# A change to a kernel

A Trainium2 kernel in raw Bass for eight cores. Each change is traced through the code before it is run; then its result is given, and at the end why.

## The inputs

From the reference program:

~~~python
D_MODEL = 1024
BATCH = 8
SEQ = 2048
DEPTH = 1
DEC_BATCH = 128
DEC_SEQ = 8
D_MIX = D_MODEL
D_A = D_MIX // 2
D_B = D_MIX - D_A
HEAD_A = 128
H_A = D_A // HEAD_A
DK = HEAD_A
DV = HEAD_A
HEAD_B = 128
H_B = D_B // HEAD_B
CHUNK_A = 64
CHUNK_B = 128
D_IN = 4 * D_A + 3 * D_B
EPS = 1e-6
def setup_inputs(seed: int = 0) -> dict:
    key = jax.random.key(seed)
    ks = jax.random.split(key, 14)
    f32 = jnp.float32
    x_prompt = jax.random.normal(ks[0], (BATCH, SEQ, D_MODEL), f32)
    x_sample = jax.random.normal(ks[1], (DEC_BATCH, DEC_SEQ, D_MODEL), f32)
    state_hgrn = 0.3 * jax.random.normal(ks[2], (DEPTH, DEC_BATCH, H_A, DK, DV), f32)
    norm_g = 1.0 + 0.02 * jax.random.normal(ks[3], (DEPTH, D_MODEL), f32)
    w_in = jax.random.normal(ks[4], (DEPTH, D_MODEL, D_IN), f32) * D_MODEL ** -0.5
    lb_logits = 0.5 * jax.random.normal(ks[5], (DEPTH + 1, D_A), f32)
    hgrn_norm_g = 1.0 + 0.02 * jax.random.normal(ks[6], (DEPTH, D_A), f32)
    sgu_ln_g = 1.0 + 0.02 * jax.random.normal(ks[7], (DEPTH, D_B), f32)
    sgu_ln_b = 0.02 * jax.random.normal(ks[8], (DEPTH, D_B), f32)
    w_s = jax.random.normal(ks[9], (DEPTH, H_B, CHUNK_B, CHUNK_B), f32) * CHUNK_B ** -0.5
    b_s = 1.0 + 0.1 * jax.random.normal(ks[10], (DEPTH, H_B, CHUNK_B), f32)
    w_out = jax.random.normal(ks[11], (DEPTH, D_MIX, D_MODEL), f32) * D_MIX ** -0.5
    final_norm_g = 1.0 + 0.02 * jax.random.normal(ks[12], (D_MODEL,), f32)
    return {"x_prompt": x_prompt, "x_sample": x_sample, "state_hgrn": state_hgrn,
            "norm_g": norm_g, "w_in": w_in, "lb_logits": lb_logits,
            "hgrn_norm_g": hgrn_norm_g, "sgu_ln_g": sgu_ln_g, "sgu_ln_b": sgu_ln_b,
            "w_s": w_s, "b_s": b_s, "w_out": w_out, "final_norm_g": final_norm_g}
~~~

## The kernel

This version passes the check below. Parts that the changes do not touch are left out, as marked.

~~~python
import numpy as np
import ml_dtypes
from contextlib import ExitStack
import concourse.bass as bass
import concourse.mybir as mybir
from concourse.bass_utils import run_bass_kernel_spmd
F32 = mybir.dt.float32
BF16 = mybir.dt.bfloat16
U8 = mybir.dt.uint8
AF = mybir.ActivationFunctionType
ALU = mybir.AluOpType
EPS = 1e-6
# ... lines 13 to 16 left out
D = 1024
DIN = 3584
# ... lines 19 to 23 left out
SI = 2
# ... lines 25 to 27 left out
class Waits:
# ... lines 29 to 31 left out
    def wait_ge(self, sem, value):
        if value > self.met.get(sem, 0):
            self.met[sem] = value
            self.e.wait_ge(sem, value)
def hs(h):
    return slice(128 * h, 128 * h + 128)
def f2(a):
    return a.rearrange("p h t -> p (h t)")
# ... lines 40 to 43 left out
def build_nc():
    nc = bass.Bass("TRN2", target_bir_lowering=False)
    def din(name, shape, dt=F32):
        return nc.dram_tensor(name, list(shape), dt, kind="ExternalInput").ap()
    def dout(name, shape, dt=F32):
        return nc.dram_tensor(name, list(shape), dt, kind="ExternalOutput").ap()
# ... lines 50 to 75 stand in the diff
    ss_o = dout("ss_o", [16, 4, 128, 128])
    vp_o = dout("vp_o", [128, 512])
    vs_o = dout("vs_o", [128, 512])
    def x_rows(i):
        n = TILE_N[i]
        return xs if i == SI else xp[128 * n:128 * n + 128, :]
    def y_rows(i):
        n = TILE_N[i]
        return ys if i == SI else yp[128 * n:128 * n + 128, :]
    with ExitStack() as es:
        def sb(name, shape, dt=F32):
            return es.enter_context(nc.sbuf_tensor(name, list(shape), dt))
        def sbn(n, name, shape, dt=F32):
            return [sb("%s%d" % (name, k), shape, dt) for k in range(n)]
        def sem(name):
            return es.enter_context(nc.semaphore(name))
        banks = [es.enter_context(nc.psum_tensor("bank%d" % k, [128, 512], F32)) for k in range(8)]
        w_in_sb = sb("w_in_sb", [128, 8, DIN], BF16)
        w_out_sb = sb("w_out_sb", [128, 8, D], BF16)
        xin = sbn(2, "xin", [128, D])
# ... lines 96 to 98 left out
        Tt = sb("Tt", [128, 4, 256])
        kk = sb("kk", [128, 4, 256], BF16)
        bb = sb("bb", [128, 4, 256])
# ... lines 102 to 115 left out
        gv = sbn(2, "gv", [128, 512])
# ... lines 117 to 119 left out
        mhalf = sb("mhalf", [128, 4])
        sTm = sbn(3, "sTm", [128, 512], BF16)
# ... lines 122 to 130 left out
        res = sbn(2, "res", [128, D])
        ssx = sbn(2, "ssx", [128, 1])
        rsx = sbn(2, "rsx", [128, 1])
        ssf = sbn(2, "ssf", [128, 1])
# ... lines 135 to 152 stand in the diff
        ones1 = sb("ones1", [1, 128])
        WcTb = sb("WcTb", [128, 512], BF16)
        WbdTb = sb("WbdTb", [128, 512], BF16)
        C_P = sb("C_P", [128, 512])
        C_S = sb("C_S", [128, 512])
        s0buf = sbn(3, "s0buf", [128, 512])
        s0b = sbn(2, "s0b", [128, 512], BF16)
        KhTm = sbn(2, "KhTm", [128, 512], BF16)
# ... lines 161 to 172 stand in the diff
               s0buf[0][:], s0buf[1][:], s0buf[2][:],
               f32view(Qt[1], "p h t -> p (h t)"), f32view(Kt[1], "p h t -> p (h t)"), f32view(Kh[1], "p h t -> p (h t)"),
               f32view(sza[1], "p h t -> p (h t)"), f32view(gu[1], "p h t -> p (h t)"), f32view(szb[1], "p h t -> p (h t)"),
# ... lines 176 to 190 stand in the diff
        a_F, a_Q, a_ZA, a_ZB, a_U, a_V, v_I = (sem(n) for n in ("a_F", "a_Q", "a_ZA", "a_ZB", "a_U", "a_V", "v_I"))
        v_kk, a_ln, v_scan, v_rcol, a_ercol, v_E, a_dcol, a_en, a_ep, v_dcS, g_Q, g_K, g_Kh = (sem(n) for n in (
            "v_kk", "a_ln", "v_scan", "v_rcol", "a_ercol", "v_E", "a_dcol", "a_en", "a_ep", "v_dcS", "g_Q", "g_K", "g_Kh"))
        v_bn, g_vpow, v_vrs, a_vhat, a_vout, v_vout = (sem(n) for n in ("v_bn", "g_vpow", "v_vrs", "a_vhat", "a_vout", "v_vout"))
        t_sc, v_sTm, t_kT, v_KhT, v_Spb, t_o, t_u, v_S = (sem(n) for n in ("t_sc", "v_sTm", "t_kT", "v_KhT", "v_Spb", "t_o", "t_u", "v_S"))
        a_osq, v_rso, g_rso, v_on, t_m, v_t1, g_Pm, g_mixB = (sem(n) for n in ("a_osq", "v_rso", "g_rso", "v_on", "t_m", "v_t1", "g_Pm", "g_mixB"))
        t_onT, v_mixA, t_out, v_res, a_fsq, v_rsf, g_rsf, a_fsc, g_y = (sem(n) for n in (
            "t_onT", "v_mixA", "t_out", "v_res", "a_fsq", "v_rsf", "g_rsf", "a_fsc", "g_y"))
        a_s0b, v_KhTm, t_q, t_uq, v_snew, a_oT, t_oT = (sem(n) for n in ("a_s0b", "v_KhTm", "t_q", "t_uq", "v_snew", "a_oT", "t_oT"))
# ... lines 200 to 204 left out
        def tensor(e):
            w = Waits(e)
            freed = {}
            turn = [0]
            def take(bank):
                if bank in freed:
                    w.wait_ge(*freed[bank])
            def proj_bank(key):
                bk = turn[0] % 3
                turn[0] += 1
                bank_of[key] = bk
# ... lines 216 to 245 stand in the diff
                    mm = e.transpose(pb[:, hs(c)], xn[:, hs(c)], idb[:])
                mm.then_inc(t_xT, 1)
                freed[bk] = (v_hT, i + 1)
            def feat(g, r, bp, full, read):
                n = tok(r)
                bk = proj_bank((g, r, bp))
# ... lines 252 to 256 left out
                for bl in range(2):
                    col = 512 * g + 128 * (2 * bp + bl)
                    for c in range(8):
                        mm = e.matmul(banks[bk][:, bl * n:(bl + 1) * n], w_in_sb[:, c, col:col + 128], hT[r % 2][:, c, 0:n],
                                      start=(c == 0), stop=(c == 7))
                mm.then_inc(full, 1)
                freed[bk] = (read, 2 * r + bp + 1)
            def rows(g, i, full, read):
                r, j = ROUND_OF[i]
                bk = proj_bank((g, i))
# ... lines 267 to 270 left out
                for c in range(8):
                    mm = e.matmul(banks[bk][:], hT[r % 2][:, c, 128 * j:128 * j + 128], w_in_sb[:, c, 512 * g:512 * g + 512],
# ... lines 273 to 275 left out
            def scores(i):
# ... lines 277 to 281 left out
                for h in range(4):
                    e.matmul(banks[3][0:64, hs(h)], Kv[:, h, t0:t0 + 64], Qv[:, h, t0:t0 + 128], start=True, stop=True)
                    mm = e.matmul(banks[3][64:128, 128 * h + 64:128 * h + 128], Kv[:, h, t0 + 64:t0 + 128],
# ... lines 285 to 291 left out
                for h in range(4):
                    mm = e.transpose(pb[:, hs(h)], Khv[:, h, t0:t0 + 128], idb[:])
                mm.then_inc(t_kT, 1)
                freed[5] = (v_KhT, i + 1)
            def o_u(i):
# ... lines 297 to 303 left out
                for h in range(4):
                    e.matmul(banks[ob][:, hs(h)], Qv[:, h, 128 * j:128 * j + 128], Spb[i % 2][:, hs(h)], start=True, stop=False)
                    mm = e.matmul(banks[ob][:, hs(h)], sTm[i % 2][:, hs(h)], Vt[i % 4][:, hs(h)], start=False, stop=True)
                mm.then_inc(t_o, 1)
# ... lines 308 to 310 left out
                for h in range(4):
                    mm = e.matmul(banks[5][:, hs(h)], KhT[i % 2][:, hs(h)], Vt[i % 4][:, hs(h)], start=True, stop=True)
                mm.then_inc(t_u, 1)
                freed[5] = (v_S, oset(i))
            def o_sample():
                take(4)
                w.wait_ge(v_sTm, SI + 1)
                w.wait_ge(v_I, SI + 1)
                for h in range(4):
                    e.matmul(banks[4][:, hs(h)], Vt[SI][:, hs(h)], sTm[2][:, hs(h)], start=(h == 0), stop=False, skip_group_check=True)
            def state_q(q):
                Qv = fm(Qt[SR], 128)
                w.wait_ge(a_s0b, q + 1)
                for h in range(4):
                    mm = e.matmul(banks[4][:, 128 * h + 8 * q:128 * h + 8 * q + 8], s0b[q % 2][:, hs(h)], Qv[:, h, 8 * q:8 * q + 8],
                                  start=False, stop=(q == 15 and h == 3), skip_group_check=True)
                mm.then_inc(t_q, 1)
                bk = 5 if q % 2 == 0 else 3
                take(bk)
                w.wait_ge(v_KhTm, q + 1)
                for h in range(4):
                    mm = e.matmul(banks[bk][:, hs(h)], KhTm[q % 2][:, hs(h)], Vt[SI][:, hs(h)], start=True, stop=True)
                mm.then_inc(t_uq, 1)
# ... lines 334 to 339 stand in the diff
                freed[4] = (v_on, SI + 1)
            def mix(i):
                Wb = WbdTb if i == SI else WcTb
                take(3)
                w.wait_ge(a_vhat, i + 1)
                for h in range(4):
                    mm = e.matmul(banks[3][:, hs(h)], vhat[i % 4][:, hs(h)], Wb[:, hs(h)], start=True, stop=True)
                mm.then_inc(t_m, 1)
                freed[3] = (v_t1, i + 1)
            def onT(i):
# ... lines 350 to 352 left out
                for h in range(4):
                    mm = e.transpose(pb[:, hs(h)], on[i % 2][:, hs(h)], idb[:])
                mm.then_inc(t_onT, 1)
                freed[7] = (v_mixA, i + 1)
            def out(i, hf):
                bk = 7 if hf == 0 else 3
# ... lines 359 to 363 left out
                for c in range(8):
                    mm = e.matmul(banks[bk][:], mixT[i % 2][:, c, :], w_out_sb[:, c, 512 * hf:512 * hf + 512], start=(c == 0), stop=(c == 7))
                mm.then_inc(t_out, 1)
                freed[bk] = (v_res, 2 * i + hf + 1)
            def F(r, bp):
                feat(G_F, r, bp, t_F, a_F)
            def Q(r, bp):
                feat(G_Q, r, bp, t_Q, a_Q)
            def ZA(r, bp):
                feat(G_ZA, r, bp, t_ZA, a_ZA)
            def ZB(r, bp):
                feat(G_ZB, r, bp, t_ZB, a_ZB)
            def U(r, bp):
                feat(G_U, r, bp, t_U, a_U)
            def V(i):
# ... lines 379 to 387 stand in the diff
            F(2, 0), onT(1), F(2, 1), scores(2), Q(2, 0), out(1, 0), Q(2, 1), o_sample(), state_q(0), ZA(2, 0), out(1, 1), xT(5)
            ZA(2, 1), state_q(1), ZB(2, 0), ZB(2, 1), state_q(2), U(2, 0), U(2, 1), state_q(3), xT(6), V(3)
# ... lines 390 to 412 left out
        def scalar(e):
            w = Waits(e)
            def cast(gi):
                for c in range(0, 8, 2):
                    k = 8 * gi + c
# ... lines 418 to 424 stand in the diff
                        e.activation(w_out_sb[:, c, 512 * hf:512 * hf + 512], wst[k % NSLOT], AF.Copy).then_inc(a_cast, 1)
            def xsq(i):
                w.wait_ge(d_xin[i % 2], 16 * (i // 2 + 1))
                w.wait_ge(t_xT, i)
                e.activation(xn[:], xin[i % 2][:], AF.Square, accum_out=ssx[i % 2][:]).then_inc(a_xsq, 1)
            def src(key, n):
                return banks[bank_of[key]][:, 0:2 * n]
            def F(r, bp):
                w.wait_ge(t_F, 2 * r + bp + 1)
                w.wait_ge(v_scan, r)
                e.activation(half(Tt, tok(r), bp), src((G_F, r, bp), tok(r)), AF.Tanh, scale=0.5).then_inc(a_F, 1)
            def ln(r):
                Tv = fm(Tt, tok(r))
                w.wait_ge(v_kk, r + 1)
                for h in range(4):
                    op = e.activation(Tv[:, h, :], Tv[:, h, :], AF.Ln, scale=lncol[:, h, 0:1], bias=lncol[:, h, 1:2])
                op.then_inc(a_ln, 1)
            def Q(r, bp):
                w.wait_ge(t_Q, 2 * r + bp + 1)
                w.wait_ge(g_Q, r)
                e.activation(half(qs, tok(r), bp), src((G_Q, r, bp), tok(r)), AF.Silu).then_inc(a_Q, 1)
            def ZA(r, bp):
                w.wait_ge(t_ZA, 2 * r + bp + 1)
                w.wait_ge(v_cast, NCAST if r == 1 else 0)
                if r >= 2:
                    w.wait_ge(v_mixA, TILES[r - 2][-1] + 1)
                e.activation(half(sza[r % 2], tok(r), bp), src((G_ZA, r, bp), tok(r)), AF.Silu).then_inc(a_ZA, 1)
            def ZB(r, bp):
                w.wait_ge(t_ZB, 2 * r + bp + 1)
                if r >= 2:
                    w.wait_ge(g_Pm, TILES[r - 2][-1] + 1)
                e.activation(half(szb[r % 2], tok(r), bp), src((G_ZB, r, bp), tok(r)), AF.Silu).then_inc(a_ZB, 1)
# ... lines 457 to 475 left out
            def U(r, bp):
                w.wait_ge(t_U, 2 * r + bp + 1)
                e.activation(half(gu[r % 2], tok(r), bp), src((G_U, r, bp), tok(r)), AF.Gelu_apprx_tanh).then_inc(a_U, 1)
# ... lines 479 to 483 left out
            def vh(i):
# ... lines 485 to 487 left out
                e.activation(vhat[i % 4][:], gv[i % 2][:], AF.Identity, scale=vrs[i % 2][:, 0:1], bias=vrs[i % 2][:, 1:2]).then_inc(a_vhat, 1)
                if i in (SI, NT_ALL - 1):
                    w.wait_ge(a_vhat, i + 1)
                    e.activation(gv[i % 2][:], gv[i % 2][:], AF.Identity, scale=vrs[i % 2][:, 0:1], bias=vrs[i % 2][:, 1:2]).then_inc(a_vout, 1)
# ... lines 492 to 502 left out
            def s0c(q):
# ... lines 504 to 506 left out
                e.activation(s0b[q % 2][:], s0buf[q % 3][:], AF.Copy).then_inc(a_s0b, 1)
            def oT():
                w.wait_ge(t_q, 16)
                w.wait_ge(d_so[1], 16 * 5)
                e.activation(oT_sb[:], banks[4][:], AF.Copy).then_inc(a_oT, 1)
            def fsq(i):
                w.wait_ge(v_res, 2 * i + 2)
                w.wait_ge(t_out, 2 * i + 2)
                e.activation(mixT[i % 2][:].rearrange("p c t -> p (c t)"), res[i % 2][:], AF.Square, accum_out=ssf[i % 2][:]).then_inc(a_fsq, 1)
# ... lines 516 to 529 stand in the diff
            U(1, 0), U(1, 1), gvv(2), vh(2), osq(1), fsq(0), fsc(0)
            F(2, 0), F(2, 1), xsq(5), ln(2), Q(2, 0), Q(2, 1), s0c(0), ZA(2, 0), ZA(2, 1), s0c(1), ZB(2, 0), fsq(1), xsq(6), ZB(2, 1), s0c(2)
            exps(2), U(2, 0), fsc(1), U(2, 1), s0c(3), gvv(3)
# ... lines 533 to 541 left out
            for r in range(3, NR):
# ... lines 543 to 545 left out
                F(r, 0), F(r, 1)
                if r + 1 < NR:
                    xsq(TILES[r + 1][0])
                ln(r), Q(r, 0), Q(r, 1), ZA(r, 0), ZA(r, 1), ZB(r, 0)
                if r + 1 < NR:
                    xsq(TILES[r + 1][1])
                ZB(r, 1), exps(r), U(r, 0), U(r, 1), osq(a), gvv(c), fsq(z), vh(c), gvv(d), fsc(z), vh(d), osq(b), fsq(a), fsc(a)
            z, (a, b) = TILES[NR - 2][-1], TILES[NR - 1]
# ... lines 554 to 561 stand in the diff
                e.tensor_scalar(lncol[:, :, 2], lncol[:, :, 1], 0.25, -0.25, ALU.mult, ALU.add).then_inc(v_lb, 1)
# ... lines 563 to 579 stand in the diff
                    w.wait_ge(d_w[k % NSLOT], 16 * (k // NSLOT + 1))
                    if gi < 7:
                        g = W_ORDER[gi]
                        e.tensor_scalar(w_in_sb[:, c, 512 * g:512 * g + 512], wst[k % NSLOT], ngc[:, c:c + 1], None, ALU.mult).then_inc(v_cast, 1)
                    else:
                        hf = gi - 7
                        e.tensor_copy(w_out_sb[:, c, 512 * hf:512 * hf + 512], wst[k % NSLOT]).then_inc(v_cast, 1)
            def xT(i):
                r, j = ROUND_OF[i]
                w.wait_ge(t_xT, i + 1)
                pb = banks[bank_of[("xT", i)]][:].bitcast(BF16)
                e.tensor_copy(hT[r % 2][:, :, 128 * j:128 * j + 128], pb.rearrange("p (c t) -> p c t", c=8)).then_inc(v_hT, 1)
            def kks(r):
                Tv, kv = fm(Tt, tok(r)), fm(kk, tok(r))
                w.wait_ge(a_F, 2 * r + 2)
                w.wait_ge(g_K, r)
                w.wait_ge(v_lb, 5)
                for h in range(4):
                    op = e.tensor_scalar(kv[:, h, :], Tv[:, h, :], lncol[:, h, 2:3], lncol[:, h, 3:4], ALU.mult, ALU.add)
                op.then_inc(v_kk, 1)
# ... lines 600 to 607 stand in the diff
                    e.tensor_copy(rcol[:], bb4[:, :, :, 63]).then_inc(v_rcol, 1)
# ... lines 609 to 615 stand in the diff
                w.wait_ge(v_rcol, k)
                w.wait_ge(g_Kh, r)
                bb4 = bb[:].rearrange("p h (j t) -> p h j t", j=2)
                E4 = E1[:].rearrange("p h (j t) -> p h j t", j=2)
                e.tensor_tensor(E4, bb4, rcol[:].unsqueeze(3).to_broadcast([128, 4, 2, 128]), ALU.subtract).then_inc(v_E, 1)
# ... lines 621 to 624 left out
            def bn(i):
                w.wait_ge(a_V, i + 1)
                e.bn_stats(stat[i % 2][:], gv[i % 2][:]).then_inc(v_bn, 1)
# ... lines 628 to 634 left out
                e.tensor_scalar(vrs[i % 2][:, 0:1], mv[i % 2][:, 1:2], EPS, None, ALU.add).then_inc(v_bn, 1)
            def vr(i):
                w.wait_ge(g_vpow, i + 1)
                e.scalar_tensor_tensor(vrs[i % 2][:, 1:2], mv[i % 2][:, 0:1], -1.0, vrs[i % 2][:, 0:1], ALU.mult, ALU.mult).then_inc(v_vrs, 1)
            def vout(i):
                k = 1 if i == SI else 2
                w.wait_ge(a_vout, k)
                e.tensor_tensor(gv[i % 2][:], gv[i % 2][:], g_bc[:], ALU.mult).then_inc(v_vout, 1)
                w.wait_ge(v_vout, 2 * k - 1)
                e.tensor_tensor(gv[i % 2][:], gv[i % 2][:], b_bc[:], ALU.add).then_inc(v_vout, 1)
            def I(i):
                w.wait_ge(t_I, i + 1)
                if i >= 4 and i - 4 != SI:
                    w.wait_ge(t_u, oset(i - 4))
                if i - 4 == SI:
                    w.wait_ge(t_uq, 16)
# ... lines 651 to 660 stand in the diff
                if i - 2 == SI:
                    w.wait_ge(v_KhTm, 16)
                e.tensor_copy(KhT[i % 2][:], banks[5][:, 256:512].bitcast(BF16)).then_inc(v_KhT, 1)
# ... lines 664 to 670 stand in the diff
                    w.wait_ge(t_o, oset(i) - 2)
                e.tensor_tensor(Spb[i % 2][:].rearrange("k (h v) -> k h v", h=4), Sst[:].rearrange("k (h v) -> k h v", h=4),
                                ercol[r % 2][:, :, j:j + 1].to_broadcast([128, 4, 128]), ALU.mult).then_inc(v_Spb, 1)
# ... lines 674 to 681 left out
            def khm(q):
                w.wait_ge(v_KhT, SI + 1)
                if q >= 2:
                    w.wait_ge(t_uq, q - 1)
                e.tensor_scalar(KhTm[q % 2][:], KhT[SI % 2][:], mcol[:, q:q + 1], None, ALU.mult).then_inc(v_KhTm, 1)
            def snew(q):
                bk = 5 if q % 2 == 0 else 3
# ... lines 689 to 691 left out
                for h in range(4):
                    e.scalar_tensor_tensor(s0buf[q % 3][:, hs(h)], s0buf[q % 3][:, hs(h)], dcolS[:, h, q:q + 1], banks[bk][:, hs(h)],
                                           ALU.mult, ALU.add).then_inc(v_snew, 1)
            def rs(i):
                w.wait_ge(a_osq, i + 1)
                e.tensor_scalar(rso[i % 2][:], sso[i % 2][:], 1.0 / 128, EPS, ALU.mult, ALU.add).then_inc(v_rso, 1)
            def onn(i):
                ob = 4 if i % 2 == 0 else 6
                w.wait_ge(g_rso, i + 1)
                e.tensor_tensor(on[i % 2][:].rearrange("t (h v) -> t h v", h=4), banks[ob][:].rearrange("t (h v) -> t h v", h=4),
                                rso[i % 2][:].unsqueeze(2).to_broadcast([128, 4, 128]), ALU.mult).then_inc(v_on, 1)
            def t1f(i):
                Cc = C_S if i == SI else C_P
                w.wait_ge(t_m, i + 1)
                w.wait_ge(a_cS, 1)
# ... lines 707 to 722 left out
            def add(i, hf):
                bk = 7 if hf == 0 else 3
# ... lines 725 to 727 left out
                    w.wait_ge(d_y[i % 2], 16 * (i // 2))
                e.tensor_tensor(res[i % 2][:, 512 * hf:512 * hf + 512], banks[bk][:], xres[i % 2][:, 512 * hf:512 * hf + 512], ALU.add).then_inc(v_res, 1)
# ... lines 730 to 737 stand in the diff
            mixA(1), sc(2), kks(2), add(1, 0), khm(0), snew(0), scan(2), add(1, 1), xT(5), khm(1), snew(1), rf(1), khm(2), snew(2), E(2)
            khm(3), snew(3), xT(6), khm(4), snew(4), bn(3), khm(5), snew(5), vr(3), khm(6), snew(6), khm(7), snew(7), khm(8), snew(8), bn(4)
# ... lines 740 to 742 left out
            rs(2), onn(2), t1f(2)
# ... lines 744 to 760 left out
        def gpsimd(e):
            w = Waits(e)
            def xnn(i):
                w.wait_ge(a_xsq, i + 1)
                e.tensor_scalar(rsx[i % 2][:], ssx[i % 2][:], 1.0 / D, EPS, ALU.mult, ALU.add).then_inc(g_xn, 1)
                w.wait_ge(g_xn, 3 * i + 1)
                e.tensor_tensor(rsx[i % 2][:], rsx[i % 2][:], mhalf[:, 0:1], ALU.pow).then_inc(g_xn, 1)
                w.wait_ge(g_xn, 3 * i + 2)
                e.tensor_scalar(xn[:], xin[i % 2][:], rsx[i % 2][:], 1.0, ALU.mult, ALU.mult).then_inc(g_xn, 1)
            def qkh(r):
                n, G = (128, 8) if r == SR else (256, 128)
                Qv, Kv, Khv = fm(Qt[r % 2], n), fm(Kt[r % 2], n), fm(Kh[r % 2], n)
                E1v, bv = fm(E1, n), fm(bb, n)
                w.wait_ge(a_Q, 2 * r + 2)
                w.wait_ge(a_ep, r + 1)
                if r == SR:
                    w.wait_ge(a_cast, NCAST)
                    w.wait_ge(v_cast, NCAST)
                elif r >= 2:
                    z = TILES[r - 2][-1]
                    if r - 2 == SR:
                        w.wait_ge(t_q, 16)
                    else:
                        w.wait_ge(t_o, oset(z))
                e.tensor_tensor(f2(Qv), f2(fm(qs, n)), f2(E1v), ALU.mult).then_inc(g_Q, 1)
                w.wait_ge(v_kk, r + 1)
                w.wait_ge(a_en, r + 1)
                e.tensor_tensor(f2(Kv), f2(fm(kk, n)), f2(bv), ALU.mult).then_inc(g_K, 1)
                if r == SR:
                    w.wait_ge(v_dcS, 1)
                w.wait_ge(g_K, r + 1)
                e.tensor_tensor(Khv.rearrange("p h (j t) -> p h j t", t=G), Kv.rearrange("p h (j t) -> p h j t", t=G),
                                E1v.rearrange("p h (j t) -> p h j t", t=G)[:, :, :, G - 1:G].to_broadcast([128, 4, n // G, G]), ALU.mult).then_inc(g_Kh, 1)
            def vpow(i):
                w.wait_ge(v_bn, 3 * i + 3)
                e.tensor_tensor(vrs[i % 2][:, 0:1], vrs[i % 2][:, 0:1], mhalf[:, 0:1], ALU.pow).then_inc(g_vpow, 1)
            def rpow(i):
                w.wait_ge(v_rso, i + 1)
                e.tensor_tensor(rso[i % 2][:], rso[i % 2][:], mhalf[:], ALU.pow).then_inc(g_rso, 1)
            def fpow(i):
                w.wait_ge(v_rsf, i + 1)
# ... lines 802 to 807 stand in the diff
                n = tok(r)
                sl = slice(128 * j, 128 * j + 128)
                w.wait_ge(a_U, 2 * r + 2)
                w.wait_ge(a_ZB, 2 * r + 2)
                e.tensor_tensor(Pm[i % 2][:].rearrange("p (h t) -> p h t", h=4), fm(gu[r % 2], n)[:, :, sl], fm(szb[r % 2], n)[:, :, sl], ALU.mult).then_inc(g_Pm, 1)
                w.wait_ge(v_t1, i + 1)
                w.wait_ge(g_Pm, i + 1)
                w.wait_ge(a_cast, NCAST)
                w.wait_ge(v_cast, NCAST)
# ... lines 817 to 832 stand in the diff
                z = TILES[r - 2][-1]
                a, b = TILES[r - 1]
                c, d = TILES[r]
                if r + 1 < NR:
                    xnn(TILES[r + 1][0]), xnn(TILES[r + 1][1])
                qkh(r), rpow(a), vpow(c), fpow(z), vpow(d), yg(z), mixB(a), rpow(b), mixB(b), fpow(a), yg(a)
            z, (a, b) = TILES[NR - 2][-1], TILES[NR - 1]
            rpow(a), fpow(z), yg(z), mixB(a), rpow(b), mixB(b), fpow(a), yg(a), fpow(b), yg(b)
        def sync(e):
# ... lines 842 to 852 stand in the diff
            def weights(gi):
                for c in range(8):
                    k = 8 * gi + c
                    if k >= NSLOT:
                        p = k - NSLOT
                        w.wait_ge(a_cast if p % 2 == 0 else v_cast, p // 2 + 1)
                    if gi < 7:
                        g = W_ORDER[gi]
                        ld(wst[k % NSLOT], w_in[128 * c:128 * c + 128, 512 * g:512 * g + 512], d_w[k % NSLOT])
                    else:
                        hf = gi - 7
                        ld(wst[k % NSLOT], w_out[128 * c:128 * c + 128, 512 * hf:512 * hf + 512], d_w[k % NSLOT])
# ... lines 865 to 870 left out
            def st(i):
                w.wait_ge(g_y, i + 1)
                ld(y_rows(i), res[i % 2][:], d_y[i % 2])
            def s0l(q):
# ... lines 875 to 878 left out
                ld(s0buf[q % 3][:].rearrange("k (h v) -> k h v", h=4), s0[q].rearrange("h k v -> k h v"), d_s0[q % 3])
# ... lines 880 to 900 stand in the diff
            xl(5), xr(2), st(0), s0l(0), s0l(1), xl(6), s0l(2)
# ... lines 902 to 931 left out
            w.wait_ge(d_vs, 16)
            w.wait_ge(d_vp, 16)
            w.wait_ge(d_sp, 16)
# ... lines 935 to 942 left out
def _consts():
# ... lines 944 to 965 stand in the diff
    x_prompt, x_sample, state_hgrn = f32(x_prompt), f32(x_sample), f32(state_hgrn)
    if "nc" not in _CACHE:
# ... lines 968 to 978 stand in the diff
    for b in range(NCORES):
        mp = dict(shared)
        mp["xp"] = x_prompt[b]
        mp["xs"] = x_sample[16 * b:16 * b + 16].reshape(128, D)
# ... lines 983 to 994 left out
~~~

## The check

Each version is built for the chip and then run in the instruction-level simulator with its race detector on. The run must end, and the outputs must be finite and agree with the reference within bounds. A version can fail by a data race, a semaphore race, a deadlock, NaN or inf, wrong values, a read of memory that it has not written, or a refusal by the build. The simulator fills memory that was never written with NaN and refuses most reads of bytes that still belong to an earlier tile.

## Change 1, to the kernel above

~~~diff
--- before.py
+++ after.py
@@ -50,26 +50,19 @@
     xp = din("xp", [SEQ, D])
     xs = din("xs", [128, D])
     s0 = din("s0", [16, 4, 128, 128])
-    norm_g = din("norm_g", [D])
     w_in = din("w_in", [D, DIN])
-    lb_logits = din("lb_logits", [2, 512])
-    hgrn_g = din("hgrn_g", [512])
+    w_out = din("w_out", [D, D])
+    par_d = din("par", [128, 40])
+    spat_d = din("spat", [128, 1024])
+    smask_d = din("smask", [128, 256])
+    bs_d = din("bs", [1, 1024])
     ln_g = din("ln_g", [512])
     ln_b = din("ln_b", [512])
-    w_s = din("w_s", [4, 128, 128])
-    b_s = din("b_s", [4, 128])
-    w_out = din("w_out", [D, D])
     fin_g = din("fin_g", [D])
     c_idb = din("c_idb", [128, 128], BF16)
     c_idf = din("c_idf", [128, 128])
-    c_maskP = din("c_maskP", [128, 512], U8)
-    c_maskS = din("c_maskS", [128, 512], U8)
-    c_maskPf = din("c_maskPf", [128, 128])
-    c_BDf = din("c_BDf", [128, 128])
-    c_resetP = din("c_resetP", [128, 1024], BF16)
-    c_resetS = din("c_resetS", [128, 128], BF16)
-    c_R8 = din("c_R8", [8, 128])
-    c_mcol = din("c_mcol", [128, 16])
+    c_mask = din("c_mask", [128, 1024], U8)
+    c_reset = din("c_reset", [128, 1152], BF16)
     yp = dout("yp", [SEQ, D])
     ys = dout("ys", [128, D])
     sp_o = dout("sp_o", [4, 128, 128])
@@ -135,18 +128,14 @@
         rsf = sbn(2, "rsf", [128, 1])
         idb = sb("idb", [128, 128], BF16)
         idf = sb("idf", [128, 128])
-        maskP = sb("maskP", [128, 512], U8)
-        maskS = sb("maskS", [128, 512], U8)
-        BDf = sb("BDf", [128, 128])
-        resetP = sb("resetP", [128, 1024], BF16)
-        resetS = sb("resetS", [128, 128], BF16)
-        R8 = sb("R8", [8, 128])
-        mcol = sb("mcol", [128, 16])
-        ngc = sb("ngc", [128, 8])
-        lbl = sb("lbl", [128, 2, 4])
+        mask = sb("mask", [128, 1024], U8)
+        maskP, maskS = mask[:, 0:512], mask[:, 512:1024]
+        reset = sb("reset", [128, 1152], BF16)
+        resetP, resetS = reset[:, 0:1024], reset[:, 1024:1152]
+        par = sb("par_sb", [128, 40])
+        ngc, ghn, gln, mcol = par[:, 0:8], par[:, 16:20], par[:, 20:24], par[:, 24:40]
+        lbl = par[:, 8:16].rearrange("p (r h) -> p r h", r=2)
         lncol = sb("lncol", [128, 4, 4])
-        ghn = sb("ghn", [128, 4])
-        gln = sb("gln", [128, 4])
         gf_bc = sb("gf_bc", [128, D])
         g_bc = sb("g_bc", [128, 512])
         b_bc = sb("b_bc", [128, 512])
@@ -161,12 +150,9 @@
         oT_sb = s0buf[1]
         bsrow = gv[0][0:1, :]
         bsrowS = gv[1][0:1, :]
-        Z8 = xin[0][0:8, 512:1024].rearrange("p (h t) -> p h t", h=4)
-        Wt = res[0][:, 0:512]
-        WcT32 = res[0][:, 512:1024]
-        WbdT32 = res[1][:, 0:512]
-        maskPf = res[1][:, 512:640]
-        beta_bc = xin[0][:, 0:512]
+        WcT32 = res[0][:, 0:512]
+        WbdT32 = res[0][:, 512:1024]
+        smask = res[1][:, 0:256]
         def f32view(t, pat):
             return t[:].rearrange(pat).bitcast(F32)
         wst = [xres[0][:, 0:512], xres[0][:, 512:1024], xres[1][:, 0:512], xres[1][:, 512:1024],
@@ -176,15 +162,15 @@
                f32view(mixT[0], "p c t -> p (c t)"), f32view(mixT[1], "p c t -> p (c t)")]
         NSLOT = len(wst)
         NCAST = 36
-        d_const, d_cols, d_vp, d_vs, d_sp = (sem(n) for n in ("d_const", "d_cols", "d_vp", "d_vs", "d_sp"))
+        d_idb, d_par, d_reset, d_prep, d_const, d_vp, d_vs, d_sp = (sem(n) for n in ("d_idb", "d_par", "d_reset", "d_prep", "d_const", "d_vp", "d_vs", "d_sp"))
         d_xin = [sem("d_xin%d" % k) for k in range(2)]
         d_xres = [sem("d_xres%d" % k) for k in range(2)]
         d_y = [sem("d_y%d" % k) for k in range(2)]
         d_s0 = [sem("d_s0_%d" % k) for k in range(3)]
         d_so = [sem("d_so_%d" % k) for k in range(3)]
         d_w = [sem("d_w%d" % k) for k in range(NSLOT)]
-        g_zero, v_lb, a_lb, t_wtr, v_wc, t_wtile, v_wbd, t_cP, a_cP, t_cS, a_cS = (sem(n) for n in (
-            "g_zero", "v_lb", "a_lb", "t_wtr", "v_wc", "t_wtile", "v_wbd", "t_cP", "a_cP", "t_cS", "a_cS"))
+        g_one, g_zero, v_lb, a_lb, v_wc, t_cP, a_cP, t_cS, a_cS = (sem(n) for n in (
+            "g_one", "g_zero", "v_lb", "a_lb", "v_wc", "t_cP", "a_cP", "t_cS", "a_cS"))
         a_cast, v_cast = sem("a_cast"), sem("v_cast")
         a_xsq, g_xn, t_xT, v_hT = (sem(n) for n in ("a_xsq", "g_xn", "t_xT", "v_hT"))
         t_F, t_Q, t_ZA, t_ZB, t_U, t_V, t_I = (sem("t_" + n) for n in ("F", "Q", "ZA", "ZB", "U", "V", "I"))
@@ -216,30 +202,19 @@
                 take(bk)
                 return bk
             def prepare():
-                w.wait_ge(d_const, 256)
-                for h in range(4):
-                    mm = e.transpose(banks[3][:, hs(h)], Wt[:, hs(h)], idf[:])
-                mm.then_inc(t_wtr, 1)
-                w.wait_ge(d_cols, 144)
-                for h in range(4):
-                    mm = e.matmul(banks[4][:, hs(h)], Z8[:, h, :], R8[:], start=True, stop=True)
-                mm.then_inc(t_wtile, 1)
-                w.wait_ge(g_zero, 3)
-                w.wait_ge(v_wc, 5)
-                for h in range(4):
-                    o = banks[5][:, hs(h)]
-                    e.matmul(o, beta_bc[:, hs(h)], WcT32[:, hs(h)], start=True, stop=False)
-                    mm = e.matmul(o, ones1[:], bsrow[:, hs(h)], start=False, stop=True)
-                mm.then_inc(t_cP, 1)
-                w.wait_ge(v_wbd, 5)
-                for h in range(4):
-                    o = banks[6][:, hs(h)]
-                    e.matmul(o, beta_bc[:, hs(h)], WbdT32[:, hs(h)], start=True, stop=False)
-                    mm = e.matmul(o, ones1[:], bsrowS[:, hs(h)], start=False, stop=True)
-                mm.then_inc(t_cS, 1)
-                freed[3], freed[4], freed[5], freed[6] = (v_wc, 5), (v_wbd, 5), (a_cP, 1), (a_cS, 1)
+                w.wait_ge(g_one, 2)
+                w.wait_ge(d_prep, 80)
+                w.wait_ge(v_wc, 4)
+                for bk, W32, row, done in ((3, WcT32, bsrow, t_cP), (6, WbdT32, bsrowS, t_cS)):
+                    for h in range(4):
+                        o = banks[bk][:, hs(h)]
+                        e.matmul(o, b_bc[:, hs(h)], W32[:, hs(h)], start=True, stop=False)
+                        mm = e.matmul(o, ones1[:], row[:, hs(h)], start=False, stop=True)
+                    mm.then_inc(done, 1)
+                freed[3], freed[6] = (a_cP, 1), (a_cS, 1)
             def xT(i):
                 bk = proj_bank(("xT", i))
+                w.wait_ge(d_idb, 16)
                 w.wait_ge(g_xn, 3 * (i + 1))
                 pb = banks[bk][:].bitcast(BF16)
                 for c in range(8):
@@ -334,6 +309,7 @@
                 freed[bk] = (v_snew, 4 * (q + 1))
             def o_turn():
                 w.wait_ge(a_oT, 1)
+                w.wait_ge(d_const, 64)
                 for h in range(4):
                     mm = e.transpose(banks[4][:, hs(h)], oT_sb[:, hs(h)], idf[:])
                 mm.then_inc(t_oT, 1)
@@ -379,9 +355,8 @@
                 rows(G_V, i, t_V, a_V)
             def I(i):
                 rows(G_I, i, t_I, v_I)
-            prepare()
             xT(0), xT(1)
-            F(0, 0), F(0, 1), Q(0, 0), Q(0, 1), ZA(0, 0), xT(2), ZA(0, 1), ZB(0, 0), ZB(0, 1), U(0, 0), U(0, 1)
+            F(0, 0), F(0, 1), Q(0, 0), Q(0, 1), prepare(), ZA(0, 0), xT(2), ZA(0, 1), ZB(0, 0), ZB(0, 1), U(0, 0), U(0, 1)
             V(0), V(1), I(0), I(1)
             F(1, 0), scores(0), F(1, 1), o_u(0), Q(1, 0), Q(1, 1), xT(3), ZA(1, 0), ZA(1, 1), scores(1), ZB(1, 0), ZB(1, 1)
             xT(4), U(1, 0), U(1, 1), V(2), o_u(1), mix(0), I(2), onT(0), mix(1), out(0, 0), out(0, 1)
@@ -418,7 +393,7 @@
                     w.wait_ge(d_w[k % NSLOT], 16 * (k // NSLOT + 1))
                     if gi < 7:
                         g = W_ORDER[gi]
-                        w.wait_ge(d_cols, 144)
+                        w.wait_ge(d_par, 16)
                         e.activation(w_in_sb[:, c, 512 * g:512 * g + 512], wst[k % NSLOT], AF.Copy, scale=ngc[:, c:c + 1]).then_inc(a_cast, 1)
                     else:
                         hf = gi - 7
@@ -516,14 +491,15 @@
             def fsc(i):
                 w.wait_ge(g_rsf, i + 1)
                 e.activation(res[i % 2][:], res[i % 2][:], AF.Copy, scale=rsf[i % 2][:]).then_inc(a_fsc, 1)
+            def spatial_bias():
+                w.wait_ge(t_cP, 1)
+                e.activation(C_P[:], banks[3][:], AF.Copy).then_inc(a_cP, 1)
+                w.wait_ge(t_cS, 1)
+                e.activation(C_S[:], banks[6][:], AF.Copy).then_inc(a_cS, 1)
             w.wait_ge(v_lb, 1)
             e.activation(lncol[:, :, 1], lncol[:, :, 0], AF.Tanh, scale=0.5).then_inc(a_lb, 1)
-            w.wait_ge(t_cP, 1)
-            e.activation(C_P[:], banks[5][:], AF.Copy).then_inc(a_cP, 1)
-            w.wait_ge(t_cS, 1)
-            e.activation(C_S[:], banks[6][:], AF.Copy).then_inc(a_cS, 1)
             xsq(0), xsq(1)
-            cast(0), cast(1), F(0, 0), cast(2), F(0, 1), ln(0), Q(0, 0), cast(3), xsq(2), Q(0, 1), ZA(0, 0), cast(4), ZA(0, 1)
+            cast(0), F(0, 0), cast(1), F(0, 1), cast(2), ln(0), Q(0, 0), cast(3), xsq(2), Q(0, 1), spatial_bias(), ZA(0, 0), cast(4), ZA(0, 1)
             ZB(0, 0), cast(5), ZB(0, 1), exps(0), U(0, 0), cast(6), U(0, 1), gvv(0), vh(0), gvv(1), vh(1)
             cast(7), cast(8)
             F(1, 0), F(1, 1), xsq(3), ln(1), Q(1, 0), Q(1, 1), ZA(1, 0), ZA(1, 1), ZB(1, 0), osq(0), xsq(4), ZB(1, 1), exps_sample()
@@ -554,8 +530,8 @@
             osq(a), fsq(z), fsc(z), osq(b), fsq(a), fsc(a), fsq(b), fsc(b)
         def vector(e):
             w = Waits(e)
-            def prepare():
-                w.wait_ge(d_cols, 144)
+            def bounds():
+                w.wait_ge(d_par, 16)
                 e.tensor_tensor(lncol[:, :, 0], lbl[:, 0, :], lbl[:, 1, :], ALU.subtract).then_inc(v_lb, 1)
                 w.wait_ge(a_lb, 1)
                 e.tensor_scalar(lncol[:, :, 3], lncol[:, :, 1], -0.25, 0.25, ALU.mult, ALU.add).then_inc(v_lb, 1)
@@ -563,17 +539,14 @@
                 e.tensor_scalar(lncol[:, :, 0], lncol[:, :, 1], -0.25, 0.25, ALU.mult, ALU.add).then_inc(v_lb, 1)
                 w.wait_ge(v_lb, 4)
                 e.tensor_scalar(lncol[:, :, 1], lncol[:, :, 1], 0.25, 0.75, ALU.mult, ALU.add).then_inc(v_lb, 1)
-                w.wait_ge(d_const, 256)
-                w.wait_ge(t_wtr, 1)
-                for h in range(4):
-                    e.tensor_tensor(WcT32[:, hs(h)], banks[3][:, hs(h)], maskPf, ALU.mult).then_inc(v_wc, 1)
-                w.wait_ge(v_wc, 4)
-                e.tensor_copy(WcTb[:], WcT32).then_inc(v_wc, 1)
-                w.wait_ge(t_wtile, 1)
-                for h in range(4):
-                    e.tensor_tensor(WbdT32[:, hs(h)], banks[4][:, hs(h)], BDf[:], ALU.mult).then_inc(v_wbd, 1)
-                w.wait_ge(v_wbd, 4)
-                e.tensor_copy(WbdTb[:], WbdT32).then_inc(v_wbd, 1)
+            def spatial():
+                w.wait_ge(d_prep, 80)
+                for k, (W32, Wb) in enumerate(((WcT32, WcTb), (WbdT32, WbdTb))):
+                    W3 = W32.rearrange("s (h t) -> s h t", h=4)
+                    m = smask[:, hs(k)].unsqueeze(1).to_broadcast([128, 4, 128])
+                    e.tensor_tensor(W3, W3, m, ALU.mult).then_inc(v_wc, 1)
+                    w.wait_ge(v_wc, 2 * k + 1)
+                    e.tensor_copy(Wb[:], W32).then_inc(v_wc, 1)
             def cast(gi):
                 for c in range(1, 8, 2):
                     k = 8 * gi + c
@@ -600,8 +573,9 @@
             def scan(r):
                 w.wait_ge(a_ln, r + 1)
                 w.wait_ge(g_K, r)
+                w.wait_ge(d_reset, 16)
                 if r != SR:
-                    e.tensor_tensor_scan(f2(bb[:]), resetP[:], f2(Tt[:]), 0.0, ALU.mult, ALU.add).then_inc(v_scan, 1)
+                    e.tensor_tensor_scan(f2(bb[:]), resetP, f2(Tt[:]), 0.0, ALU.mult, ALU.add).then_inc(v_scan, 1)
                     w.wait_ge(v_scan, r + 1)
                     bb4 = bb[:].rearrange("p h (j t) -> p h j t", j=2)
                     w.wait_ge(a_ercol, r if r <= SR else r - 1)
@@ -609,7 +583,7 @@
                 else:
                     Tv, bv = fm(Tt, 128), fm(bb, 128)
                     for h in range(4):
-                        op = e.tensor_tensor_scan(bv[:, h, :], resetS[:], Tv[:, h, :], 0.0, ALU.mult, ALU.add)
+                        op = e.tensor_tensor_scan(bv[:, h, :], resetS, Tv[:, h, :], 0.0, ALU.mult, ALU.add)
                     op.then_inc(v_scan, 1)
             def E(r):
                 k = r if r > SR else r + 1
@@ -651,10 +625,11 @@
                 e.tensor_copy(Vt[i % 4][:], banks[bank_of[(G_I, i)]][:]).then_inc(v_I, 1)
             def sc(i):
                 w.wait_ge(t_sc, i + 1)
-                w.wait_ge(g_zero, 7)
+                w.wait_ge(d_const, 64)
+                w.wait_ge(g_zero, 5)
                 if i != SI and i >= 2:
                     w.wait_ge(t_o, oset(i - 2) if i - 2 != SI else oset(1))
-                e.copy_predicated(sTm[2 if i == SI else i % 2][:], (maskS if i == SI else maskP)[:], banks[3][:]).then_inc(v_sTm, 1)
+                e.copy_predicated(sTm[2 if i == SI else i % 2][:], maskS if i == SI else maskP, banks[3][:]).then_inc(v_sTm, 1)
                 w.wait_ge(t_kT, i + 1)
                 if i >= 2 and i - 2 != SI:
                     w.wait_ge(t_u, oset(i - 2))
@@ -664,7 +639,7 @@
             def spb(i):
                 r, j = ROUND_OF[i]
                 k = r if r > SR else r + 1
-                w.wait_ge(g_zero, 7)
+                w.wait_ge(g_zero, 5)
                 w.wait_ge(a_ercol, k)
                 w.wait_ge(v_S, oset(i) - 1)
                 if oset(i) >= 3:
@@ -730,8 +705,8 @@
             def rf(i):
                 w.wait_ge(a_fsq, i + 1)
                 e.tensor_scalar(rsf[i % 2][:], ssf[i % 2][:], 1.0 / D, EPS, ALU.mult, ALU.add).then_inc(v_rsf, 1)
-            prepare()
-            cast(0), cast(1), xT(0), xT(1), cast(2), kks(0), cast(3), scan(0), cast(4), xT(2), cast(5), E(0), cast(6)
+            bounds()
+            xT(0), xT(1), cast(0), cast(1), kks(0), cast(2), spatial(), scan(0), cast(3), cast(4), xT(2), cast(5), E(0), cast(6)
             bn(0), vr(0), bn(1), vr(1), I(0), I(1), cast(7), cast(8)
             sc(0), kks(1), spb(0), upd(0), scan(1), xT(3), rs(0), sc(1), dcs(), onn(0), xT(4), spb(1), upd(1), bn(2), vr(2), t1f(0), vout(2)
             rs(1), I(2), onn(1), mixA(0), t1f(1), add(0, 0), add(0, 1), rf(0)
@@ -802,6 +777,7 @@
                 e.tensor_tensor(rsf[i % 2][:], rsf[i % 2][:], mhalf[:, 0:1], ALU.pow).then_inc(g_rsf, 1)
             def yg(i):
                 w.wait_ge(a_fsc, i + 1)
+                w.wait_ge(d_const, 64)
                 e.tensor_tensor(res[i % 2][:], res[i % 2][:], gf_bc[:], ALU.mult).then_inc(g_y, 1)
             def mixB(i):
                 r, j = ROUND_OF[i]
@@ -817,16 +793,16 @@
                 if i >= 2:
                     w.wait_ge(a_fsq, i - 1)
                 e.tensor_tensor(mixT[i % 2][:, 4:8, :].rearrange("p h t -> p (h t)"), t1[i % 2][:], Pm[i % 2][:], ALU.mult).then_inc(g_mixB, 1)
-            e.memset(mhalf[:], -0.5).then_inc(g_zero, 1)
-            e.memset(ones1[:], 1.0).then_inc(g_zero, 1)
+            e.memset(mhalf[:], -0.5).then_inc(g_one, 1)
+            e.memset(ones1[:], 1.0).then_inc(g_one, 1)
+            w.wait_ge(g_one, 2)
+            xnn(0), xnn(1)
             e.memset(sTm[0][:], 0.0).then_inc(g_zero, 1)
             e.memset(sTm[1][:], 0.0).then_inc(g_zero, 1)
             e.memset(sTm[2][:], 0.0).then_inc(g_zero, 1)
             e.memset(Sst[:, 0:256], 0.0).then_inc(g_zero, 1)
             e.memset(Sst[:, 256:512], 0.0).then_inc(g_zero, 1)
-            w.wait_ge(d_const, 256)
-            w.wait_ge(g_zero, 7)
-            xnn(0), xnn(1), xnn(2), qkh(0), vpow(0), vpow(1)
+            xnn(2), qkh(0), vpow(0), vpow(1)
             xnn(3), rpow(0), xnn(4), qkh(1), vpow(2), mixB(0), rpow(1), mixB(1), fpow(0), yg(0)
             xnn(5), fpow(1), xnn(6), qkh(2), yg(1), vpow(3), vpow(4), rpow(2), mixB(2)
             for r in range(3, NR):
@@ -842,11 +818,7 @@
             w = Waits(e)
             def ld(o, i_, s):
                 e.dma_start(out=o, in_=i_).then_inc(s, 16)
-            def cols(o, i_):
-                e.dma_start(out=o, in_=i_, allow_slow_non_contiguous=True).then_inc(d_cols, 16)
             def xl(i):
-                if i == 0:
-                    w.wait_ge(t_cS, 1)
                 if i >= 2:
                     w.wait_ge(g_xn, 3 * (i - 1))
                 ld(xin[i % 2][:], x_rows(i), d_xin[i % 2])
@@ -880,21 +852,21 @@
             def s0s(q):
                 w.wait_ge(v_snew, 4 * (q + 1))
                 ld(ss_o[q].rearrange("h k v -> k h v"), s0buf[q % 3][:].rearrange("k (h v) -> k h v", h=4), d_so[q % 3])
-            for o, i_ in ((idb[:], c_idb), (idf[:], c_idf), (maskP[:], c_maskP), (maskS[:], c_maskS), (BDf[:], c_BDf), (resetP[:], c_resetP),
-                          (resetS[:], c_resetS), (R8[:], c_R8), (mcol[:], c_mcol), (gf_bc[:], fin_g.partition_broadcast(128)),
-                          (g_bc[:], ln_g.partition_broadcast(128)), (b_bc[:], ln_b.partition_broadcast(128)),
-                          (bsrow, b_s.rearrange("h t -> (h t)").unsqueeze(0)), (maskPf, c_maskPf), (beta_bc, ln_b.partition_broadcast(128)),
-                          (Wt.rearrange("p (h s) -> p h s", h=4), w_s.rearrange("h t s -> t h s"))):
+            ld(par[:], par_d, d_par)
+            xl(0)
+            ld(idb[:], c_idb, d_idb)
+            xl(1)
+            weights(0)
+            ld(reset[:], c_reset, d_reset)
+            weights(1)
+            for o, i_ in ((res[0][:], spat_d), (smask, smask_d), (gv[0][0:1, :], bs_d[:, 0:512]), (gv[1][0:1, :], bs_d[:, 512:1024])):
+                ld(o, i_, d_prep)
+            ld(b_bc[:], ln_b.partition_broadcast(128), d_prep)
+            xl(2)
+            weights(2), weights(3)
+            for o, i_ in ((mask[:], c_mask), (gf_bc[:], fin_g.partition_broadcast(128)), (g_bc[:], ln_g.partition_broadcast(128)), (idf[:], c_idf)):
                 ld(o, i_, d_const)
-            cols(ngc[:], norm_g.rearrange("(c p) -> p c", p=128))
-            cols(lbl[:], lb_logits.rearrange("r (h k) -> k r h", k=128))
-            cols(ghn[:], hgrn_g.rearrange("(h v) -> v h", v=128))
-            cols(gln[:], ln_g.rearrange("(h e) -> e h", e=128))
-            for h in range(4):
-                cols(Z8[:, h, :].rearrange("t (j s) -> t j s", j=16), w_s[h, 0:8, 0:8].unsqueeze(1).broadcast_to([8, 16, 8]))
-            cols(bsrowS.rearrange("o (h j t) -> o h j t", h=4, j=16), b_s[:, 0:8].unsqueeze(1).broadcast_to([4, 16, 8]).unsqueeze(0))
-            xl(0), xl(1)
-            weights(0), weights(1), weights(2), weights(3), xl(2), weights(4), weights(5), weights(6), weights(7), weights(8)
+            weights(4), weights(5), weights(6), weights(7), weights(8)
             xr(0), xl(3), xl(4), xr(1)
             w.wait_ge(v_vout, 2)
             ld(vs_o, gv[SI % 2][:], d_vs)
@@ -944,22 +916,24 @@
     p = np.arange(128)
     tri = (p[:, None] <= p[None, :])
     same = (p[:, None] // 8 == p[None, :] // 8) & (p[:, None] % 8 <= p[None, :] % 8)
-    c = {}
-    c["c_idb"] = np.eye(128, dtype=np.float32).astype(ml_dtypes.bfloat16)
-    c["c_idf"] = np.eye(128, dtype=np.float32)
-    c["c_maskP"] = np.ascontiguousarray(np.tile(tri.astype(np.uint8), (1, 4)))
-    c["c_maskS"] = np.ascontiguousarray(np.tile(same.astype(np.uint8), (1, 4)))
-    c["c_maskPf"] = tri.astype(np.float32)
-    c["c_BDf"] = same.astype(np.float32)
-    rp = np.ones((128, 1024), np.float32)
-    rp[:, ::128] = 0
-    c["c_resetP"] = rp.astype(ml_dtypes.bfloat16)
-    rs = np.ones((128, 128), np.float32)
-    rs[:, ::8] = 0
-    c["c_resetS"] = rs.astype(ml_dtypes.bfloat16)
-    c["c_R8"] = (np.arange(8)[:, None] == (p[None, :] % 8)).astype(np.float32)
-    c["c_mcol"] = (p[:, None] // 8 == np.arange(16)[None, :]).astype(np.float32)
-    return c
+    rst = np.ones((128, 1152), np.float32)
+    rst[:, 0:1024:128] = 0
+    rst[:, 1024::8] = 0
+    return {
+        "c_idb": np.eye(128, dtype=np.float32).astype(ml_dtypes.bfloat16),
+        "c_idf": np.eye(128, dtype=np.float32),
+        "c_mask": np.ascontiguousarray(np.concatenate([np.tile(tri, (1, 4)), np.tile(same, (1, 4))], 1).astype(np.uint8)),
+        "smask": np.ascontiguousarray(np.concatenate([tri, same], 1).astype(np.float32)),
+        "c_reset": rst.astype(ml_dtypes.bfloat16),
+    }
+def _columns(norm_g, lb_logits, hgrn_g, ln_g):
+    p = np.arange(128)
+    return np.ascontiguousarray(np.concatenate([
+        norm_g.reshape(8, 128).T, lb_logits.reshape(8, 128).T, hgrn_g.reshape(4, 128).T, ln_g.reshape(4, 128).T,
+        (p[:, None] // 8 == np.arange(16)[None, :]).astype(np.float32)], 1))
+def _spatial(w_s):
+    wt = w_s.transpose(2, 0, 1)
+    return np.ascontiguousarray(np.concatenate([wt.reshape(128, 512), np.tile(wt[0:8, :, 0:8], (16, 1, 16)).reshape(128, 512)], 1))
 def kernel(x_prompt, x_sample, state_hgrn, norm_g, w_in, lb_logits, hgrn_norm_g,
            sgu_ln_g, sgu_ln_b, w_s, b_s, w_out, final_norm_g):
     f32 = lambda a: np.ascontiguousarray(np.asarray(a, dtype=np.float32))
@@ -968,11 +942,12 @@
         _CACHE["nc"] = build_nc()
     nc = _CACHE["nc"]
     consts = _consts()
+    w_s, b_s = f32(w_s).reshape(4, 128, 128), f32(b_s).reshape(4, 128)
     shared = {
-        "norm_g": f32(norm_g).reshape(D), "w_in": f32(w_in).reshape(D, DIN), "lb_logits": f32(lb_logits).reshape(2, 512),
-        "hgrn_g": f32(hgrn_norm_g).reshape(512), "ln_g": f32(sgu_ln_g).reshape(512), "ln_b": f32(sgu_ln_b).reshape(512),
-        "w_s": f32(w_s).reshape(4, 128, 128), "b_s": f32(b_s).reshape(4, 128), "w_out": f32(w_out).reshape(D, D),
-        "fin_g": f32(final_norm_g).reshape(D),
+        "w_in": f32(w_in).reshape(D, DIN), "w_out": f32(w_out).reshape(D, D),
+        "par": _columns(f32(norm_g).reshape(D), f32(lb_logits).reshape(2, 512), f32(hgrn_norm_g).reshape(512), f32(sgu_ln_g).reshape(512)),
+        "spat": _spatial(w_s), "bs": np.ascontiguousarray(np.concatenate([b_s.reshape(1, 512), np.tile(b_s[:, 0:8], (1, 16)).reshape(1, 512)], 1)),
+        "ln_g": f32(sgu_ln_g).reshape(512), "ln_b": f32(sgu_ln_b).reshape(512), "fin_g": f32(final_norm_g).reshape(D),
     }
     shared.update(consts)
     in_maps = []
~~~

### Trace

1. The diff, in order.
 - DRAM inputs: `par`, `spat`, `smask`, `bs`, `c_mask`, `c_reset` replace twelve tensors.
 - SBUF: `mask`, `reset`, `par` with views `maskP`, `maskS`, `resetP`, `resetS`, `ngc`, `lbl`, `ghn`, `gln`, `mcol`; `BDf` and `R8` go.
 - Aliases: `WcT32`, `WbdT32` are the halves of `res[0]`, `smask` is in `res[1]`; `Z8`, `Wt`, `maskPf`, `beta_bc` go.
 - Semaphores: `d_idb`, `d_par`, `d_reset`, `d_prep`, `g_one` in; `d_cols`, `t_wtr`, `t_wtile`, `v_wbd` out.
 - Tensor: `prepare` uses banks 3 and 6 and moves after `Q(0, 1)`; `xT` waits on `d_idb`; `o_turn` on `d_const` 64.
 - Scalar: cast waits on `d_par`; `spatial_bias` moves after `Q(0, 1)`; casts are reordered.
 - Vector: `bounds` and `spatial`; `scan` waits on `d_reset`; `sc` and `spb` on `g_zero` 5, `sc` also on `d_const` 64.
 - GpSimd: `xnn(0), xnn(1)` go before five memsets; `yg` waits on `d_const`.
 - Sync: new load order, no `t_cS` wait in `xl(0)`.
 - Host: `_consts`, `_columns`, `_spatial`, `shared`.

2. Inputs and shapes. `_columns` has 8+8+4+4+16 = 40 columns; the views take 0:8, 8:16, 16:20, 20:24, 24:40. `lb_logits.reshape(8, 128).T` puts row r, head h in column 4r+h, which `"p (r h) -> p r h"` with r=2 reads back. `norm_g.reshape(8, 128).T` is [p, c], as the old rearrangement. All declared inputs have a host entry: `smask`, `c_mask`, `c_reset`, `c_idb`, `c_idf` from consts, the rest in `shared`. SBUF shrinks.

3. Is the spatial weight still the same? Old: `Wt` [t, (h s)] transposed to [s, t]. New: `w_s.transpose(2, 0, 1)` is [s, h, t], masked by `tri`, s <= t. Old sample: `Z8[:, h, :]` transposed times `R8` gives w[h, q%8, p%8] at (p, q). New: tile (16, 1, 16) of `wt[0:8, :, 0:8]` gives wt[p%8, h, q%8], the same element, times `same`. The bias row tile repeats b[h, 0:8] sixteen times per head, as before. `b_bc` holds the same broadcast of `ln_b` that `beta_bc` held. `rst[:, 1024::8]` and `rst[:, 0:1024:128]` equal the old resets. Values agree.

4. Counts. `d_prep`: four loads plus `b_bc`, 5 x 16 = 80. `d_const`: four loads, 64. Each waited value is its semaphore's total, so no partial set of increments can meet it; the Trainium skill's DMA page warns that two DMAs sharing a semaphore can satisfy an intermediate value early, and none is waited here. `g_one` reaches 2, `g_zero` 5. `v_wc`: k=0 multiply gives 1, wait 1, copy gives 2; k=1 gives 3, wait 3, copy 4; `prepare` waits 4.

5. Does the new load order deadlock? `wst` has 4+3+3+3+2 = 15 slots. `weights(1)` ends at k=15, p=0, needing `a_cast` 1. Scalar reaches `cast(0)` after `xsq(1)`, which needs `t_xT` 1, hence `d_idb`, `g_xn` 3 and `xl(0)`; all are issued before `weights(0)`. `xl(2)` needs `g_xn` 3, the same chain. `weights(2)`, k=16..23, p=1..8, needs up to `v_cast` 4 and `a_cast` 5, the first element of scalar's `cast(1)` (k=8, loaded). `F(0, 0)` before it needs only the first weight group. `weights(3)`, p up to 16, needs `a_cast` 9, k=16, from `weights(2)`, and `v_cast` 8. `weights(4)`, p up to 24, needs `a_cast` 13, the first of `cast(3)`, after `ln(0)` and `Q(0, 0)`; `ln(0)` needs `kks(0)`, placed before Vector's `cast(2)`. Every wait points upstream. The last, k=71, p=56, needs `a_cast` 29, in `cast(7)`; the same rule, still behind.

6. Can `prepare` and `spatial_bias` lock? Tensor waits for `v_wc` 4; Vector reaches `spatial()` after `cast(2)`, whose loads depend on nothing of Tensor's later work. Scalar runs `cast(3)`, `xsq(2)`, `Q(0, 1)`, then waits `t_cP` and `t_cS`. `cast(3)` needs `weights(3)`, which needs `cast(2)` only; `xsq(2)` needs `t_xT` 2 and `xl(2)`. No cycle.

7. Do banks 4 and 5, no longer filled at the start, get read unwritten? Bank 5's transpose output is read at columns 256:512 only; the matmuls of `o_u` rewrite all 512 before the state update. `o_u` also writes all of bank 4. Bank 3 is subtler: `scores` writes rows 64:128 only in the right half of each head, yet `copy_predicated` is given `banks[3][:]`. The unwritten quarter now holds the C_P product from `prepare`, which covers all 128 x 512 and precedes `scores(0)`. It is finite and masked out. Closed by `(3, WcT32, bsrow, t_cP)`.

8. Bank conflicts: Scalar reads bank 3 after `t_cP`, bank 6 after `t_cS`; `freed[3]` and `freed[6]` hold `a_cP` and `a_cS`, consumed by the next takes. The take lines of `scores` and `o_u` are left out, and the diff leaves them alone.

9. Reuse of aliases. `gv[0]` row 0 is read by Tensor; `gvv(0)` overwrites it on Scalar, which has waited `t_cP` and `t_cS` in `spatial_bias`. `res[0]` is read by the `prepare` matmuls and next written by `add(0, 0)` after a `t_out` wait; the skill's TensorE page says matmuls complete in program order, so the earlier reads are over. `smask` is read by Vector alone before `add(1, ...)`, with `v_wc` waits and later `t_out` between. `xin[0]` no longer has an alias, so dropping the `t_cS` wait frees nothing in use. `xin[0]` reload waits `g_xn` 3.

10. Readers that lost the blanket waits. `ngc`, `mcol`, `ghn`, `gln` on Vector: covered by `d_par` in `bounds()`; on Scalar by the line in `cast`. `idb`: the first `xT` waits, and later transposes follow it. `g_bc` in `vout(2)`: `sc(0)` earlier on Vector waited `d_const` 64; `b_bc`: `spatial()` waited. `gf_bc`: `yg` waits. `idf`: `o_turn` waits. `resetP`, `resetS`: `scan` waits. `WcTb`, `WbdTb` in `mix`: Tensor waited `v_wc` 4. `C_P`, `C_S` in `t1f`: `a_cS`. `mhalf` before `xnn(0)`: `g_one` 2. `ones1`: the same semaphore in `prepare`.

11. GpSimd order: `xnn(1)` overwrites `xn` after `a_xsq` 2, and `xsq(1)` itself waited `t_xT` 1. `sTm` and `Sst` memsets come later, yet `sc` and `spb` wait for all five.

12. Operand legality: `W32.rearrange` is in place with an exact element match; the mask is a broadcast SBUF view, both inputs starting at partition 0; everything is fp32. Views replace `[:]` handles where an access pattern is expected.

13. Forecast: no fault was met. The riskiest access is the whole-bank read of bank 3 in `sc(0)`, closed by `prepare` filling that bank. Left-out lines keep a small doubt. The version should pass.

Verdict before the run: it passes the check (chance of passing: 90 in 100).

### Result

The version passed the check. It also gave the right result on a Trainium2 chip.

## Why change 1 passed

A near version read memory that it had not written, or went out of bounds:

~~~text
RuntimeError: Attempt to read data for psum tensor bank3 (id: 4) accessed memory that's partially uninitialized
~~~

From that version to this one (the hunks that bear on the fault; 7 others are left out):

~~~diff
--- before.py
+++ after.py
@@ -204,6 +204,7 @@
             def prepare():
                 w.wait_ge(g_one, 2)
+                w.wait_ge(d_prep, 80)
                 w.wait_ge(v_wc, 4)
-                for bk, W32, row, done in ((5, WcT32, bsrow, t_cP), (6, WbdT32, bsrowS, t_cS)):
+                for bk, W32, row, done in ((3, WcT32, bsrow, t_cP), (6, WbdT32, bsrowS, t_cS)):
                     for h in range(4):
                         o = banks[bk][:, hs(h)]
@@ -211,5 +212,5 @@
                         mm = e.matmul(o, ones1[:], row[:, hs(h)], start=False, stop=True)
                     mm.then_inc(done, 1)
-                freed[5], freed[6] = (a_cP, 1), (a_cS, 1)
+                freed[3], freed[6] = (a_cP, 1), (a_cS, 1)
             def xT(i):
                 bk = proj_bank(("xT", i))
@@ -493,5 +494,5 @@
             def spatial_bias():
                 w.wait_ge(t_cP, 1)
-                e.activation(C_P[:], banks[5][:], AF.Copy).then_inc(a_cP, 1)
+                e.activation(C_P[:], banks[3][:], AF.Copy).then_inc(a_cP, 1)
                 w.wait_ge(t_cS, 1)
                 e.activation(C_S[:], banks[6][:], AF.Copy).then_inc(a_cS, 1)
~~~

The place most easily broken is the first `copy_predicated(..., banks[3][:])` in `sc(0)`. `scores(0)` writes rows 0:64 of bank 3 in full, but rows 64:128 only in the right half of each head (`128 * h + 64:128 * h + 128`). Four 64 by 64 blocks, a quarter of the bank, stay unwritten, and the read covers the whole bank whatever the mask says.

Before the change, the `w_s` transposes into `banks[3][:, hs(h)]` had filled all 512 columns. Change 1 removes them. The loop `((3, WcT32, bsrow, t_cP), (6, WbdT32, bsrowS, t_cS))` replaces that filling: four full 128 by 128 products cover bank 3 before `scores(0)`. `freed[3]` as `(a_cP, 1)` and the copy of `banks[3][:]` into `C_P` keep the bank's reuse ordered.

The near version put that product in bank 5, so nothing filled bank 3 before `scores(0)`. Its message names `bank3` as "partially uninitialized". It does not name the reader; likely it is the copy in `sc(0)`. The deciding rule, that a read of partly unwritten PSUM is refused, comes from the message. The mask discards those elements, so wrong outputs on a chip from them are unlikely; no chip run of the near version is shown.

The trace in hindsight. The forecast was right. Step 7 decided it: it found the quarter of bank 3 that `scores` leaves out and the bank-3 product that fills it, the exact spot of the near version's message.

Step 1, "replace twelve tensors", is false: thirteen inputs go, five parameter tensors and eight constants. Step 2, "the rest in `shared`", is false for `xp`, `xs` and `s0`, which are set for each core in `mp`. Step 6, "which needs `cast(2)` only", is false: `weights(3)`, p 9 to 16, waits for `a_cast` 6 to 9 and `v_cast` 5 to 8, so for both engines' `cast(1)` as well as Scalar's first of `cast(2)`.

The claim in step 5 about `F(0, 0)`'s weights, and in step 9 the `t_out` wait of `add`, rested on left-out lines. The pass settles the doubts about deadlock and buffer reuse for the checked run.

To carry over. When a change removes set-up work that used a PSUM bank, check whether a later partial write followed by a whole-bank read, even a masked one, relied on that work to fill the bank.
